# A change to a kernel

A Trainium2 kernel in raw Bass. Each change is traced through the code before it is run; then its result is given, and at the end why.

## The inputs

From the reference program:

~~~python
D_MODEL = 1024
BATCH = 1
SEQ = 256
DEPTH = 2
PLE_DIM = 256
SC_WIDTH = 512
SC_CONV = 3
GLA_HEADS = 4
GLA_DK = 64
GLA_DV = 128
GLA_GATE_RANK = 16
GLA_TAU = 16.0
GLA_CHUNK = 64
MLA_HEADS = 4
MLA_NOPE = 128
MLA_ROPE = 64
MLA_V = 128
MLA_Q_RANK = 256
MLA_KV_RANK = 128
ROPE_THETA = 10000.0
Q_BLOCK = 128
N_GROUPS = 8
EXPERTS_PER_GROUP = 8
N_EXPERTS = N_GROUPS * EXPERTS_PER_GROUP
TOP_K = 2
EXPERT_HIDDEN = 256
MOE_BLOCK = 128
DN_ALPHA = (2 * DEPTH) ** 0.25
DN_BETA = (8 * DEPTH) ** -0.25
LN_EPS = 1e-5
RMS_EPS = 1e-6
GLA_QK = GLA_HEADS * GLA_DK
GLA_VW = GLA_HEADS * GLA_DV
MLA_QK = MLA_NOPE + MLA_ROPE
MLA_VW = MLA_HEADS * MLA_V
IN_SPLIT_SIZES = (SC_WIDTH, SC_WIDTH, SC_WIDTH,
                  GLA_QK, GLA_QK, GLA_VW, GLA_GATE_RANK, GLA_VW,
                  MLA_Q_RANK, MLA_KV_RANK, MLA_ROPE,
                  D_MODEL, D_MODEL, D_MODEL)
BR_WIDTH = SC_WIDTH + GLA_VW + MLA_VW
kernel_name = "hybrid_conv_gla_mla_hmoe_deepnorm"
~~~

The reference program's inputs, by name, type and shape:

~~~text
x: float32 [1, 256, 1024]
p: float32 [2, 1, 256, 256]
positions: int32 [1, 256]
ln0_g: float32 [1024]
ln0_b: float32 [1024]
w_in: float32 [2, 1024, 6608]
w_conv: float32 [2, 3, 512]
w_gla_gate: float32 [2, 16, 256]
b_gla_gate: float32 [2, 256]
gla_norm_g: float32 [2, 128]
mla_q_norm_g: float32 [2, 256]
mla_kv_norm_g: float32 [2, 128]
w_uq: float32 [2, 256, 768]
w_ukv: float32 [2, 128, 1024]
w_br: float32 [2, 1536, 1024]
w_o: float32 [2, 1024, 1024]
ln1_g: float32 [2, 1024]
ln1_b: float32 [2, 1024]
w_grp: float32 [2, 1024, 8]
b_grp: float32 [2, 8]
w_exp: float32 [2, 1024, 8, 8]
b_exp: float32 [2, 8, 8]
w_gate: float32 [2, 64, 1024, 256]
w_up: float32 [2, 64, 1024, 256]
w_down: float32 [2, 64, 256, 1024]
ln2_g: float32 [2, 1024]
ln2_b: float32 [2, 1024]
w_ple_gate: float32 [2, 1024, 1024]
b_ple_gate: float32 [2, 1024]
w_ple_up: float32 [2, 256, 1024]
ln3_g: float32 [2, 1024]
ln3_b: float32 [2, 1024]
~~~

## The kernel

This version passes the check below. Parts that the changes do not touch are left out, as marked.

~~~python
from contextlib import ExitStack
import numpy as np
import concourse.bass as bass
from concourse import mybir
F32 = mybir.dt.float32
I32 = mybir.dt.int32
U32 = mybir.dt.uint32
ALU = mybir.AluOpType
ACT = mybir.ActivationFunctionType
AX = mybir.AxisListType
D, SEQ, DEPTH, PLE = 1024, 256, 2, 256
T, K = SEQ // 128, D // 128
# ... lines 13 to 15 left out
MH, NOPE, ROPE, MV, QR, KVR = 4, 128, 64, 128, 256, 128
NG, EPG, NE, HID = 8, 8, 64, 256
ALPHA = float((2 * DEPTH) ** 0.25)
LN_EPS, RMS_EPS = 1e-5, 1e-6
SCALE = float((NOPE + ROPE) ** -0.5)
NLG = NG + NE
C_B, C_C, C_X = 0, SC, 2 * SC
C_QK = 3 * SC
C_V = C_QK + 2 * GH * DK
C_LR = C_V + GH * DV
C_R = C_LR + LR
C_LAT = C_R + GH * DV
LAT = QR + KVR + ROPE
C_GATE = C_LAT + LAT
RING = 12
SLOT = 2048
GROUPS = NE // 4
OVER = 16
ALLG = GROUPS + OVER // 4
ROUND = 2
JOBS = ["xT0_lo", "xT0_hi", "xT1_lo", "xT1_hi", "lat", "grP", "gqk", "vecT", "glr", "z", "latT", "krT", "gvQ",
        "gvR", "qn", "qr", "kn", "vv", "ktT", "ab", "qrT", "AT", "sc0", "kv0", "kv2", "sc1", "cxP", "cxQ", "pT0", "pT1",
        "glao", "uT", "yc", "none", "none"]
DVE_STEPS = ["xs_rv_ready", "first_r", "ws_rv_ready", "vg_ready", "rs_ready", "xs_cx_ready", "ws_cx_ready", "t2_cx_ready",
             "t4_cx_ready", "u_ready", "asg0_ready", "x1_half", "gmax_ready", "dtop_ready", "asg_ready"]
BRANCHES = ("a", "c", "b")
BROW = {"a": 0, "b": 1, "c": 2}
for _b in BRANCHES:
    JOBS += [f"gate_{_b}P", f"gate_{_b}Q", f"br_{_b}0", f"br_{_b}1"]
    if _b == "a":
        JOBS += ["ybT"]
JOBS += ["mT0_lo", "mT0_hi", "mT1_lo", "mT1_hi", "wo00", "wo01", "wo10", "wo11", "x1T0_lo", "x1T0_hi", "none", "none", "logit0", "x1T1_lo", "x1T1_hi", "none",
         "none", "rank", "none", "none", "none", "none", "acc0", "acc1"]
JOBS += ["pu0", "pTr", "x2T0_hi", "pu1", "pg00", "x2T0_lo", "x2T1_hi", "pg10", "none", "x2T1_lo", "pg11", "none",
         "none", "pg01", "none", "none"]
assert len(JOBS) % 4 == 0
JOBS_OF = [len([j for j in JOBS[p::4] if j != "none"]) for p in range(4)]
UNITS = ["lat0", "lat1", "gr0", "gr1", "gqk0", "gqk1", "gv0", "gv1", "uq", "ukv", "ab0", "ab1", "ac0", "ac1",
         "ax0", "ax1"]
for _b in BRANCHES:
    UNITS += [f"gate_{_b}00", f"gate_{_b}10", f"gate_{_b}11", f"gate_{_b}01", f"wbr_{_b}0", f"wbr_{_b}1"]
UNITS += ["wo_00", "wo_01", "wo_10", "wo_11", "ln1"]
MOE0 = len(UNITS)
MOE_UNITS = ALLG * 12
TAIL = ["p", "pup", "pgw00", "pgw01", "pgw10", "pgw11", "bple", "ln2", "ln3"]
TAIL0 = MOE0 + MOE_UNITS
PER_LAYER = TAIL0 + len(TAIL)
OVERG = OVER // 4
MID = GROUPS // 2
LAST_DOWN = range(MOE0 + 12 * (ALLG - 1) + 8, MOE0 + 12 * ALLG)
SIG, MERGED, EARLY, LATE, XSLOT = RING + 1, RING, RING + 2, RING + 8, RING + 9
SLOTS = RING + 10
def split_runs(slots):
    runs, n = [], 0
    for end in (4, 8, 10, 12):
        while n < end:
            m, step = n + 1, None
            while m < end and XSLOT not in (slots[m - 1], slots[m]) and (slots[m] < RING) == (slots[n] < RING):
                d = slots[m] - slots[m - 1]
                if d <= 0 or step not in (None, d):
                    break
                step, m = d, m + 1
            runs.append((n, m))
            n = m
# ... lines 80 to 85 left out
    for L in range(DEPTH):
# ... lines 87 to 125 left out
def build(nc, a):
    ctx = ExitStack()
    with ctx:
        def sb(name, shape, dt=F32):
            return ctx.enter_context(nc.sbuf_tensor(name, shape, dt))
        def sem(name):
            return ctx.enter_context(nc.semaphore(name))
# ... lines 133 to 138 left out
        tri = sb("tri", [128, 128])
        ones = sb("ones", [128, 128])
# ... lines 141 to 251 left out
        NR = 4 * (ALLG + 1)
        rankx = v2(area(T * NR), T, NR)
# ... lines 254 to 258 left out
        cnt = v2(area(NE), NE)
# ... lines 260 to 269 left out
        asg = pads[:, 1296:1424].rearrange("p (t n) -> p t n", t=T)
# ... lines 271 to 298 left out
            "bcum_ready exps_ready gla_in_ready ktF_ready qr_ready "
            "ya_ready max0_ready exp0_ready "
            "soft0_ready max1_ready exp1_ready soft1_ready o_squares "
            "xp0_ready xp_ready gexp_ready etop_ready over_ready table_ready "
            "alpha_ready acc_begun router_sums_ready "
            "first_rv silu_ready_rs cs_ready ang_ready").split()}
        dve_steps = sem("dve_steps")
        for n in DVE_STEPS:
            ev[n] = dve_steps
        ws_ready, xs_ready = sem("weight_sums"), sem("x_sums")
        rv_full, rv_read = sem("rv_products"), sem("rv_products_read")
        cx_full, cx_read = sem("cx_products"), sem("cx_products_read")
        product_full, product_read = sem("product_full"), sem("product_read")
        branch_full, branch_read = sem("branch_products"), sem("branch_products_read")
        branch_ws, ys_ready = sem("branch_weight_sums"), sem("y_sums")
        sig_ready = sem("sig_ready")
        gate_summed, merged_ready = sem("gate_summed"), sem("merged_ready")
        sig_used, pgs_sig = sem("sig_used"), sem("ple_sigmoid")
        P_ready, gathered, xg_a, xg_d = sem("P_ready"), sem("gathered"), sem("xg_by_act"), sem("xg_by_dve")
        pwt_full, pwt_ready = sem("pwt_full"), sem("pwt_ready")
        h_full, silu_ready, h_ready = sem("h_full"), sem("silu_ready"), sem("h_ready")
        ht_full, ht_ready = sem("ht_full"), sem("ht_ready")
        y_low, y_full, y_ready, y_high = sem("y_low_full"), sem("y_full"), sem("y_ready"), sem("y_high")
        combined, last_parts = sem("combined"), sem("last_down_third_quarter")
        last_quarter, low_combined = sem("last_down_quarter"), sem("low_combined")
        out_done = sem("out_done")
        last_half, out_half = sem("last_half"), sem("out_half")
        last_low = sem("last_product_low")
        passed = sem("waits_passed")
        power_in, power_out = sem("power_in"), sem("power_out")
        eps_added, mixed = sem("eps_added"), sem("mixed")
        first_rank, second_logits, first_P = sem("first_rank"), sem("second_logits"), sem("first_P")
# ... lines 331 to 336 stand in the diff
        def job(name):
            n = JOBS.index(name)
            return n % 4, len([j for j in JOBS[n % 4:n:4] if j != "none"])
        def pair(name):
            p = job(name)[0]
            return ps[:, 2 * p:2 * p + 2, :].rearrange("p a b -> p (a b)")
        def half(name, i):
            return ps[:, 2 * job(name)[0] + i, :]
        def place(h):
            return 2 * (h % 2) + h // 2
        def block_of(t, h):
            return 4 * (h % 2) + 2 * t + h // 2
        def wait_full(eng, name, L):
            p, i = job(name)
            eng.wait_ge(full[p], L * JOBS_OF[p] + (i + 1))
        def wait_free(eng, name, L):
            p, i = job(name)
            eng.wait_ge(free[p], L * JOBS_OF[p] + (i + 1))
        def wait_read(eng, name, L):
            p, i = job(name)
            eng.wait_ge(free[p], L * JOBS_OF[p] + (i + 2))
        def unit_pos(name):
            return UNITS.index(name) if name in UNITS else TAIL0 + TAIL.index(name)
        def slot_ap(i):
            if i < RING:
                return ring[:, i, :]
            if i == XSLOT:
                return x.rearrange("p t d -> p (t d)")
            o = slot0 + SLOT * (i - RING)
            return S[:, o:o + SLOT]
        def run_ap(slots):
# ... lines 368 to 370 left out
            if slots[0] == XSLOT:
                return slot_ap(XSLOT).unsqueeze(1)
# ... lines 373 to 398 left out
            def link(self, ins):
                self.c += 1
                ins.then_inc(self.s, 1)
                self.eng.wait_ge(self.s, self.base + self.c)
        def xT_turn(L, rnd, t):
            return 6 * L + 2 * rnd + t + 1
        def power(L, what, t=0):
# ... lines 406 to 409 left out
        def _(sp):
# ... lines 411 to 413 left out
            def wait_slot(q, L):
# ... lines 415 to 417 left out
                elif slot == XSLOT:
                    once(sp, "xp_ready", L)
                    once(sp, "acc_begun", L)
                elif slot == SIG:
                    sp.wait_ge(sig_used, 6 * L + 6)
                elif slot == MERGED:
                    wait_full(sp, "mT1_hi", L)
                elif slot in (EARLY + 1, EARLY + 2):
                    sp.wait_ge(sig_used, 6 * L + 6)
                elif slot == EARLY + 5:
                    wait_full(sp, "ybT", L)
                elif slot >= RING:
# ... lines 430 to 436 left out
            def small_loads(L):
# ... lines 438 to 444 left out
                sp.dma_start(gnorm[:, :], a["gla_norm_g"][L:L + 1, :].to_broadcast([128, DV])).then_inc(small, 16)
# ... lines 446 to 451 left out
                sp.dma_start(br[:, 0:NG], a["b_grp"][L:L + 1, :].to_broadcast([128, NG])).then_inc(small, 16)
                sp.dma_start(br[:, NG:NLG], a["b_exp"][L:L + 1, :].to_broadcast([128, NE])).then_inc(small, 16)
# ... lines 454 to 458 left out
            for L in range(DEPTH):
                for q, name in enumerate(UNITS):
                    if q == 4:
                        if L == 0:
                            sp.dma_start(slot_ap(PLAN[0]["carried"]), a["ln0"].rearrange("g d -> (g d)").unsqueeze(0)
                                         .to_broadcast([128, 2 * D])).then_inc(landed[PLAN[0]["carried"]], 16)
# ... lines 465 to 467 left out
                    elif name[:-1] in starts:
                        rows_unit(q, L, a["w_in"], 512 * int(name[-1]), 4, starts[name[:-1]], 512)
                    elif name == "uq":
                        rows_unit(q, L, a["w_uq"], 0, 2, 0, MH * (NOPE + ROPE))
                    elif name == "ukv":
                        rows_unit(q, L, a["w_ukv"], 0, 1, 0, MH * (NOPE + MV))
                    elif name.startswith("gate_"):
                        c0 = C_GATE + D * BROW[name[5]] + 512 * int(name[6])
                        rows_unit(q, L, a["w_in"], 512 * int(name[7]), 4, c0, 512)
                    elif name.startswith("wbr_"):
                        rows_unit(q, L, a["w_br"], 512 * BROW[name[4]], 4, 512 * int(name[5]), 512)
                    elif name.startswith("wo_"):
                        rows_unit(q, L, a["w_o"], 512 * int(name[4]), 4, 512 * int(name[3]), 512)
                    elif name == "ln1":
                        issue(q, L, a["ln1"][L:L + 1, :, :].rearrange("l g d -> l (g d)")
                              .to_broadcast([128, 2 * D]), slot_ap(PLAN[L]["slots"][q]))
# ... lines 484 to 494 left out
                def load_part(m, part, g=None, skipped=0):
# ... lines 496 to 500 left out
                    for n in part:
# ... lines 502 to 504 left out
                        elif n == n0:
# ... lines 506 to 550 left out
                for i, name in enumerate(TAIL):
                    q = TAIL0 + i
                    if name in ("ln2", "ln3"):
                        issue(q, L, a[name][L:L + 1, :, :].rearrange("l g d -> l (g d)")
                              .to_broadcast([128, 2 * D]), slot_ap(PLAN[L]["slots"][q]))
                    elif name == "p":
                        rows_unit(q, L, a["p"], 0, T, 0, PLE)
                    elif name == "pup":
                        rows_unit(q, L, a["w_ple_up"], 0, 2, 0, D)
                    elif name.startswith("pgw"):
                        rows_unit(q, L, a["w_ple_gate"], 512 * int(name[4]), 4, 512 * int(name[3]), 512)
                    elif name == "bple":
                        issue(q, L, a["b_ple_gate"][L:L + 1, :].to_broadcast([128, D]),
# ... lines 564 to 571 left out
        def _(pool):
# ... lines 573 to 590 left out
            pool.memset(ones[:, :], 1.0)
            pool.memset(tri[:, :], 1.0)
# ... lines 593 to 607 left out
            pool.affine_select(out=tri[:, :], in_=tri[:, :], compare_op=ALU.is_gt, fill=0.0, base=0,
# ... lines 609 to 627 left out
        def _(pe):
            mm = pe.matmul
            def start_job(name, L):
                wait_free(pe, name, L)
            def end_job(name, ins):
                ins.then_inc(full[job(name)[0]], 1)
            def fm(name, units, L, nk=K, rhs=None, release=True):
# ... lines 635 to 640 left out
                for m in range(4):
                    for k in range(nk):
                        ins = mm(out[:, m * SEQ:m * SEQ + SEQ], w[k // per][:, k % per, m * 128:m * 128 + 128],
# ... lines 644 to 649 left out
            def tm_tile(name, units, L, ncols, t):
# ... lines 651 to 653 left out
                for k in range(K):
# ... lines 655 to 660 left out
                    ins = mm(half(name, t)[:, 0:ncols], xT[:, k, 128 * t:128 * t + 128], w[k // 4][:, k % 4, :],
# ... lines 662 to 677 left out
            def product(out, lhsT, rhs, more=False, signal=None):
                last = lhsT.shape[1] - 1
                for k in range(last + 1):
                    ins = mm(out, lhsT[:, k, :], rhs[:, k, :], start=(k == 0 and not more), stop=(k == last),
                             skip_group_check=True)
# ... lines 683 to 691 left out
            def keep_clock(out, n):
                for _ in range(n):
                    mm(out, ident[:, :], ident[:, :].unsqueeze(1).to_broadcast([128, out.shape[1], 128]), start=True, stop=True)
# ... lines 695 to 712 left out
            def tm_quarter(name, unit_names, lhsT, L, t, n, between=None):
                start_job(name, L)
                for k in range(K):
# ... lines 716 to 719 left out
                    ins = mm(half(name, 0), lhsT[:, k, 128 * t:128 * t + 128], w[:, k % 4, :],
# ... lines 721 to 734 left out
            for L in range(DEPTH):
# ... lines 736 to 756 left out
                for k in range(K):
                    j, n = k % 4, (LR if k == K - 1 else 32)
                    ins = mm(pair("glr")[32 * j:32 * j + n, 0:SEQ], wl[:, LR * k:LR * k + n], xT[:, k, :],
# ... lines 760 to 772 left out
                for i in range(2):
                    ins = mm(pair("z")[:, i * SEQ:i * SEQ + SEQ], wgg[:, i * 128:i * 128 + 128], glrT,
# ... lines 775 to 802 left out
                for h in range(MH):
                    for k in range(2):
                        ins = mm(pair("qn")[:, h * SEQ:h * SEQ + SEQ], wuq[:, k, h, 0:NOPE], cqT[:, k, :],
# ... lines 806 to 811 left out
                for t in range(T):
                    for k in range(2):
                        ins = mm(half("qr", t)[:, 0:MH * ROPE], cqT[:, k, 128 * t:128 * t + 128],
# ... lines 815 to 819 left out
                for h in range(MH):
                    ins = mm(pair("kn")[:, h * SEQ:h * SEQ + SEQ], wukv[:, h, 0:NOPE], ckvT, start=True, stop=True)
                end_job("kn", ins)
                start_job("vv", L)
                for t in range(T):
                    ins = mm(half("vv", t), ckvT[:, 128 * t:128 * t + 128], wukv[:, :, NOPE:NOPE + MV],
# ... lines 826 to 837 left out
                end_job("ktT", mm(half("ktT", 1)[:, 0:2 * NLG], ones[:, :], router_sums, start=True, stop=True))
# ... lines 839 to 851 left out
                for t in range(T):
                    for h in range(GH):
                        o, rows_of_h = block_of(t, h) * 128, slice(64 * (h % 2), 64 * (h % 2) + 64)
                        ins = mm(pair("AT")[:, o:o + 128], ke[rows_of_h, h // 2, 128 * t:128 * t + 128],
                                 qpad[rows_of_h, h, 128 * t:128 * t + 128], start=True, stop=True)
                end_job("AT", ins)
                def scores(name, t, nkeys):
                    start_job(name, L)
                    for h in range(MH):
                        o = (h // 2) * nkeys
                        mm(half(name, h % 2)[:, o:o + nkeys], qnT[:, h, 128 * t:128 * t + 128], knT[:, h, 0:nkeys],
                           start=(h < 2), stop=False, skip_group_check=True)
                    for h in range(MH):
                        o, rows_of_h = (h // 2) * nkeys, slice(64 * (h % 2), 64 * (h % 2) + 64)
                        ins = mm(half(name, h % 2)[:, o:o + nkeys], qrT[rows_of_h, h // 2, 128 * t:128 * t + 128],
                                 krT[rows_of_h, h % 2, 0:nkeys], start=False, stop=True, skip_group_check=True)
# ... lines 868 to 873 left out
                def increments(name, chunks):
                    start_job(name, L)
                    for c in chunks:
                        p0, t = 64 * (c % 2), c // 2
                        for i in range(2):
                            ins = mm(half(name, c % 2)[:, i * 256:i * 256 + 256], kt[p0:p0 + 64, t, i, :],
# ... lines 880 to 922 left out
                for t in range(T):
                    for h in range(GH):
                        mm(half("glao", t)[:, h * 128:h * 128 + 128], ATm[:, block_of(t, h), :], vg[:, t, h * 128:h * 128 + 128],
                           start=(h == 0), stop=False, skip_group_check=True)
                for h in range(GH):
                    for c in (1, 2, 3):
                        t, p0 = c // 2, 64 * (c % 2)
                        ins = mm(half("glao", t)[p0:p0 + 64, h * 128:h * 128 + 128], qpad[:, h, 64 * c:64 * c + 64],
                                 St[:, c - 1, h // 2, (h % 2) * 128:(h % 2) * 128 + 128],
                                 start=False, stop=True, skip_group_check=True)
# ... lines 933 to 944 left out
                for h in range(MH):
                    o = h * SEQ
                    ins = mm(pair("yc")[:, o:o + SEQ], vm[:, 0, h * 128:h * 128 + 128], pT0[:, h, :],
                             start=True, stop=True, skip_group_check=True)
                    if h == 0:
                        flush(ins)
                    ins = mm(pair("yc")[:, o + 128:o + 256], vm[:, 1, h * 128:h * 128 + 128], pT1[:, h, :],
                             start=False, stop=True, skip_group_check=True)
# ... lines 953 to 1048 left out
                wait_read(pe, "mT0_lo", L)
                tm_quarter("wo00", wo, xT, L, 0, 0, {3: lambda: wait_read(pe, "mT0_hi", L)})
                merged_transposes(1, 0)
                merged_transposes(1, 1)
                tm_quarter("wo01", wo, xT, L, 0, 1)
                wait_xT("mT", L, 1)
                def mixed_transposes(t, n):
                    name = f"x1T{t}_{('lo', 'hi')[n]}"
                    start_job(name, L)
                    pe.wait_ge(mixed, 5 * L + 2 * t + n + 1)
                    for kk in range(4):
                        k = 4 * n + kk
                        ins = pe.transpose(half(name, 0)[:, kk * 128:kk * 128 + 128],
                                           x[:, t, k * 128:k * 128 + 128], ident[:, :])
                        if kk == 0:
                            flush(ins)
                    end_job(name, ins)
                def last_transposes(i):
                    if i == 0:
                        start_job("x1T1_hi", L)
                    pe.wait_ge(mixed, 5 * L + 4 + i)
                    for kk in (2 * i, 2 * i + 1):
                        ins = pe.transpose(half("x1T1_hi", i)[:, kk * 128:kk * 128 + 128],
                                           x[:, 1, 512 + kk * 128:640 + kk * 128], ident[:, :])
                    if i == 0:
                        ins.then_inc(x1T_low, 1)
                    else:
                        end_job("x1T1_hi", ins)
                def logits(t, n):
                    if (t, n) != (1, 1):
                        wait_read(pe, f"x1T{t}_{('lo', 'hi')[n]}", L)
                    if (t, n) == (0, 0):
                        start_job("logit0", L)
                    out = half("logit0", 0) if t == 0 else half("rank", 1)
                    for k in range(4 * n, 4 * n + 4):
                        if (t, k) == (1, 4):
                            pe.wait_ge(x1T_low, 2 * L + 2)
                        elif (t, k) == (1, 6):
                            wait_read(pe, "x1T1_hi", L)
                        ins = mm(out[:, 0:NLG], x1T_of[t][:, k, :], wr[:, k, :], start=(k == 0), stop=(k == K - 1))
                        if k == 0:
                            flush(ins)
                    if (t, n) == (0, 1):
                        end_job("logit0", ins)
                    elif n == 1:
                        ins.then_inc(second_logits, 1)
                def rank_of_first_tile():
                    start_job("rank", L)
# ... lines 1097 to 1104 stand in the diff
                tm_quarter("wo10", wo, xT, L, 1, 0, {3: first_tile_mixed})
                pe_release(2)
                logits(0, 0)
                logits(0, 1)
                def last_output_product():
                    start_job("wo11", L)
                    w = [unit(un, L).rearrange("p (k n) -> p k n", k=4) for un in wo[2:4]]
                    for i in range(2):
                        c = slice(256 * i, 256 * i + 256)
                        for k in range(K):
                            ins = mm(half("wo11", i)[:, c], xT[:, k, 128:256], w[k // 4][:, k % 4, c],
                                     start=(k == 0), stop=(k == K - 1), skip_group_check=True)
                            if (i, k) == (0, 0):
# ... lines 1118 to 1129 stand in the diff
                def begin_acc(t, part=0):
                    if part == 0:
                        start_job(f"acc{t}", L)
                    if t == 0:
                        pe.wait_ge(xfinal, xT_turn(L, 1, t))
                    for n in range(2):
                        if t == 1 and n != part:
                            continue
                        if (t, n) == (1, 0):
                            once(pe, "x1_half", L)
                        ins = mm(half(f"acc{t}", n), alpha_ident, x[:, t, 512 * n:512 * n + 512],
                                 start=True, stop=True, skip_group_check=True)
# ... lines 1142 to 1149 stand in the diff
                def gather_of_first_tile():
                    wait_read(pe, "logit0", L)
                    pe.wait_ge(x_ready, xT_turn(L, 1, 1) + 1)
                    pe.wait_ge(first_P, L + 1)
                    once(pe, "xp0_ready", L)
                    for k in range(K):
                        mm(ps[:, k // 4, (k % 4) * 128:(k % 4) * 128 + 128], xT[:, k, 0:128], Psel[0][:, 0, :],
                           start=(k % 4 == 0), stop=False, skip_group_check=True)
                def gather_of_second_tile(c):
                    pe.wait_ge(P_ready, c)
                    once(pe, "xp_ready", L)
                    for k in range(K):
                        ins = mm(ps[:, k // 4, (k % 4) * 128:(k % 4) * 128 + 128], xT[:, k, 128:256], Psel[0][:, 1, :],
                                 start=False, stop=True, skip_group_check=True)
                        if k == 3:
                            ins.then_inc(gathered_low, 1)
                    ins.then_inc(gathered, 1)
                gather_of_first_tile()
                keep_clock(ps[:, 7, :].rearrange("p (a n) -> p a n", a=4), IDLE["router"])
                begin_acc(1, 0)
                pe_release(1)
                pe.wait_ge(xfinal, xT_turn(L, 1, 1))
                pe.sem_inc(ring_free, pending[0])
# ... lines 1173 to 1181 stand in the diff
                    n0, n1 = run_of(L, s, n)
                    if n == n0:
                        turn = 16 * PLAN[L][count][q]
                        each = 16 * (n1 - n0 if count == "over" else 1) * (1 if n < 10 else 2)
                        pe.wait_ge(arrived[leader_of(L, s, n)], turn if isinstance(step, int) else step * each + turn)
                    return slot_ap(PLAN[L]["slots"][q])
                def gather(c, pb):
                    pe.wait_ge(P_ready, c)
                    for k in range(K):
                        for t in range(T):
                            ins = mm(ps[:, k // 4, (k % 4) * 128:(k % 4) * 128 + 128], xT[:, k, 128 * t:128 * t + 128],
                                     Psel[pb][:, t, :], start=(t == 0), stop=(t == T - 1))
                        if k == 3:
                            ins.then_inc(gathered_low, 1)
                    ins.then_inc(gathered, 1)
                def gather_taken(c):
                    pe.wait_ge(xg_a, c)
                    pe.wait_ge(xg_d, c)
                def gate_up(s, arrived, count, step=0, first=False, between=None, taken=None):
                    for i in range(2):
                        w = [slot_of(s, 4 * i + j, arrived, count, step).rearrange("p (k n) -> p k n", k=K)
                             for j in range(4)]
                        for k in range(K):
                            if taken is not None and i == 0 and k % 4 == 0:
                                pe.wait_ge(xg_a if k == 0 else xg_d, taken)
                            for j in range(4):
                                ins = mm(ps[32 * j:32 * j + 32, 2, i * 256:i * 256 + 256],
                                         xgT[:, k, 32 * j:32 * j + 32], w[j][:, k, :],
# ... lines 1210 to 1232 left out
                def down(s, arrived, count, step=0, parted=False):
# ... lines 1234 to 1240 left out
                    for n, cc in order:
# ... lines 1242 to 1245 left out
                        elif parted and cc == 1:
                            pe.wait_ge((last_parts, last_quarter)[n], 64 * (L + 1))
                        for j in range(4):
                            ins = mm(ps[32 * j:32 * j + 32, n, :], hT[:, cc, 32 * j:32 * j + 32],
                                     w[j][:, cc, n * 512:n * 512 + 512], start=(cc == 0), stop=(cc == 1),
                                     skip_group_check=parted)
# ... lines 1252 to 1255 left out
                def combination(t, n):
                    return mm(half(f"acc{t}", n), PwT[:, 128 * t:128 * t + 128], ysb[:, n * 512:n * 512 + 512],
                              start=False, stop=True, skip_group_check=True)
# ... lines 1259 to 1269 left out
                def last_combine(c):
# ... lines 1271 to 1276 left out
                    end_job("acc0", combination(0, 1))
                    end_job("acc1", combination(1, 1))
# ... lines 1279 to 1287 left out
                def section(s0, ends):
# ... lines 1289 to 1303 left out
                    if first:
                        gather_of_second_tile(c0 + 1)
                        wait_read(pe, "rank", L)
# ... lines 1307 to 1344 left out
                def ple_up(n, t):
# ... lines 1346 to 1348 left out
                    for k in range(2):
                        ins = mm(half(f"pu{n}", t), pT[:, k, 128 * t:128 * t + 128],
# ... lines 1351 to 1370 left out
                def last_quarter_in_eighths():
                    start_job("pg11", L)
                    w = [unit(un, L).rearrange("p (k n) -> p k n", k=4) for un in pgw[2:4]]
                    for c in (slice(0, 256), slice(256, 512)):
                        for k in range(K):
                            ins = mm(half("pg11", c.start // 256)[:, c], xT[:, k, 128:256], w[k // 4][:, k % 4, c],
                                     start=(k == 0), stop=(k == K - 1), skip_group_check=True)
# ... lines 1378 to 1386 left out
        def _(act):
            ch = Chain(act, act_chain)
            link = ch.link
            def done(name, ins):
                ins.then_inc(free[job(name)[0]], 1)
            def copy_out(name, L, dst, src):
                wait_full(act, name, L)
                done(name, act.copy(dst, src))
# ... lines 1395 to 1402 left out
            def xT_low(prefix, L, t, gb):
# ... lines 1404 to 1413 left out
                else:
                    done(name, ins)
# ... lines 1416 to 1421 left out
            for L in range(DEPTH):
# ... lines 1423 to 1437 left out
                done("gqk", ins)
# ... lines 1439 to 1448 left out
                done("latT", ins)
# ... lines 1450 to 1484 left out
                for n, b in enumerate(BRANCHES):
# ... lines 1486 to 1488 left out
                    done(f"gate_{b}P", act.activation(sig[:, 0, 0, :], half(f"gate_{b}P", 0), ACT.Sigmoid))
# ... lines 1490 to 1508 left out
                wait_full(act, "logit0", L)
# ... lines 1510 to 1512 left out
                wait_read(act, "logit0", L)
                act.copy(pair("logit0"), unit("ln1", L)[:, 0:D]).then_inc(gain_ready, 1)
                mixed_copy(1, 0)
                act.wait_ge(x1T_low, 2 * L + 1)
                act.copy(x1T_of[1][:, 4:6, :], half("x1T1_hi", 0)[:, 0:256].rearrange("p (k n) -> p k n", k=2)).then_inc(x1T_low, 1)
                copy_out("x1T1_hi", L, x1T_of[1][:, 6:8, :], half("x1T1_hi", 1)[:, 256:512].rearrange("p (k n) -> p k n", k=2))
                act.wait_ge(second_logits, L + 1)
# ... lines 1520 to 1594 left out
        def _(dve):
            ch = Chain(dve, dve_chain)
            link = ch.link
            def done(name, ins):
                ins.then_inc(free[job(name)[0]], 1)
# ... lines 1600 to 1622 left out
            def xT_high(prefix, L, t, gb):
# ... lines 1624 to 1629 left out
                done(name, ins)
# ... lines 1631 to 1666 left out
            for L in range(DEPTH):
# ... lines 1668 to 1692 left out
                done("lat", ins)
# ... lines 1694 to 1729 left out
                done("vecT", dve.tensor_copy(vecT[:, :], pair("vecT")[:, 0:65]))
# ... lines 1731 to 1735 left out
                done("z", ins)
# ... lines 1737 to 1744 left out
                for i in range(2):
                    for c in range(4):
                        o = slice(64 * c, 64 * c + 64)
                        ins = dve.tensor_tensor_scan(bcum[:, i, o], ones[:, 0:64], zb[:, i, o], 0.0, ALU.mult, ALU.add)
# ... lines 1749 to 1754 left out
                link(dve.tensor_tensor(wr_bias, wr, vecT[:, 25:33].unsqueeze(2).to_broadcast([128, K, NLG]), ALU.mult))
                dve.tensor_reduce(router_sums[:, 0:NLG], wr_bias.rearrange("p k n -> p n k"), AX.X, ALU.add)
                link(dve.tensor_tensor(wr, wr, vecT[:, 17:25].unsqueeze(2).to_broadcast([128, K, NLG]), ALU.mult))
# ... lines 1758 to 1781 left out
                for t in range(T):
                    q1, q2 = qv[:, t, :, 0:32], qv[:, t, :, 32:64]
                    cb = cos[:, t, :].unsqueeze(1).to_broadcast([128, MH, 32])
                    sbb = sin[:, t, :].unsqueeze(1).to_broadcast([128, MH, 32])
# ... lines 1786 to 1789 left out
                done("qr", ins)
# ... lines 1791 to 1796 left out
                done("vv", ins)
# ... lines 1798 to 1801 left out
                ins = dve.scalar_tensor_tensor(wr, sums[:, NLG:2 * NLG].unsqueeze(1).to_broadcast([128, K, NLG]),
                                               -1.0 / D, wr, ALU.mult, ALU.add)
                done("ktT", ins)
# ... lines 1805 to 1819 left out
                ins = dve.copy_predicated(ATm[:, :, :],
                                          gmask[:, :].unsqueeze(1).to_broadcast([128, T * GH, 128]),
                                          pair("AT").rearrange("p (a n) -> p a n", n=128))
                done("AT", ins)
                def mask_and_max(t, name, sct, n):
# ... lines 1825 to 1830 left out
                    ins = dve.tensor_tensor(dst[:, :, :, n - 128:n], src[:, :, :, n - 128:n],
                                            smask[:, :].unsqueeze(1).unsqueeze(1).to_broadcast([128, 2, 2, 128]), ALU.add)
                    done(name, ins)
# ... lines 1834 to 1848 left out
                for c in (1, 2):
# ... lines 1850 to 1855 left out
                    if c == 1:
                        done("kv0", ins)
                        wait_read(dve, "kv0", L)
                    else:
                        done("kv2", ins)
# ... lines 1861 to 1880 left out
                def weight_sum(n, b, i):
# ... lines 1882 to 1888 left out
                    elif i == 1:
                        wait_unit(dve, f"gate_{b}00", L)
                        ins = dve.tensor_tensor(t2, w12, w11, ALU.add)
                    elif i == 2:
# ... lines 1893 to 1927 left out
                def norm_gain():
                    once(dve, "silu_ready_rs", L)
                    link(dve.tensor_tensor(rs.rearrange("p t h n -> p (t h) n"), rs.rearrange("p t h n -> p (t h) n"),
                                           gnorm[:, :].unsqueeze(1).to_broadcast([128, T * GH, DV]), ALU.mult))
                def attention_out():
# ... lines 1933 to 1939 left out
                    done("glao", ins)
# ... lines 1941 to 1947 left out
                def branch_weight_sum(n, b, i):
# ... lines 1949 to 1953 left out
                    elif i == 1:
                        wait_unit(dve, f"wbr_{b}0", L)
                        ins = dve.tensor_tensor(t2_branch, w12, w11, ALU.add)
                    elif i == 2:
# ... lines 1958 to 1974 left out
                def merged_high(t):
                    wait_full(dve, f"mT{t}_hi", L)
                    done(f"mT{t}_hi", dve.tensor_copy(xT[:, 4:8, 128 * t:128 * t + 128],
                                                      half(f"mT{t}_hi", 0).rearrange("p (k n) -> p k n", k=4)))
                def branch_out(n, b):
# ... lines 1980 to 1987 left out
                    def merge(t, h, value, of=None):
# ... lines 1989 to 1992 left out
                        else:
                            done(of, ins)
# ... lines 1995 to 2032 left out
                    done(f"br_{b}1", ins)
# ... lines 2034 to 2044 left out
                for n, b in enumerate(BRANCHES):
# ... lines 2046 to 2064 left out
                    elif n == 1:
# ... lines 2066 to 2076 left out
                    done(f"gate_{b}Q", ins)
# ... lines 2078 to 2092 left out
                def last_residual(i):
# ... lines 2094 to 2096 left out
                    else:
                        wait_full(dve, "wo11", L)
                    ins = dve.scalar_tensor_tensor(x[:, 1, o], x[:, 1, o], ALPHA, half("wo11", i)[:, c], ALU.mult, ALU.add)
                    ins.then_inc(mixed, 1)
                    dve.wait_ge(mixed, 5 * L + 4 + i)
                    if i == 1:
                        alone_inc(free[job("wo11")[0]])
# ... lines 2104 to 2106 left out
                def centre_and_gain(t):
# ... lines 2108 to 2112 left out
                    if t == 1:
                        dve.wait_ge(gain_ready, L + 1)
                        gain = pair("logit0")
# ... lines 2116 to 2132 left out
                def select(t):
                    dve.wait_ge(power_out, power(L, "ln1", t))
                    if t == 0:
                        wait_full(dve, "logit0", L)
                        done("logit0", dve.scalar_tensor_tensor(lg[:, 0, :], half("logit0", 0)[:, 0:NLG], rstd[:, 0:1],
                                                                br[:, :], ALU.mult, ALU.add))
                        wait_read(dve, "logit0", L)
                    else:
                        dve.wait_ge(second_logits, L + 1)
                        link(dve.scalar_tensor_tensor(lg[:, 1, :], half("rank", 1)[:, 0:NLG], rstd[:, 1:2],
                                                      br[:, :], ALU.mult, ALU.add))
                    alone(dve)
                    signalled("gmax_ready", t, dve.max(rt[:, t, 0:8], lg[:, t, 0:NG]))
                    link(dve.max_index(idx[:, t, :], rt[:, t, 0:8], lg[:, t, 0:NG]))
                    link(dve.tensor_copy(rt[:, t, 20:21], idx[:, t, 0:1]))
                    link(dve.tensor_scalar(rt[:, t, 32:40], iota[:, 0:NG], rt[:, t, 20:21], OTHER_GROUP,
                                           ALU.not_equal, ALU.mult))
                    o = by_group[:, t, :]
                    link(dve.tensor_tensor(o.rearrange("p (g e) -> p g e", e=EPG),
                                           lg[:, t, NG:NLG].rearrange("p (g e) -> p g e", e=EPG),
                                           rt[:, t, 32:40].unsqueeze(2).to_broadcast([128, NG, EPG]), ALU.add))
                    alone(dve)
                    signalled("dtop_ready", t, dve.max(rt[:, t, 8:16], o))
                    alone(dve)
                    link(dve.max_index(idx[:, 2 + t, :], rt[:, t, 8:16], o))
                    link(dve.tensor_copy(rt[:, t, 25:27], idx[:, 2 + t, 0:2]))
                    link(dve.tensor_scalar(asg[:, t, :], iota[:, :], rt[:, t, 25:26], None, ALU.is_equal))
                    ins = dve.scalar_tensor_tensor(asg[:, t, :], iota[:, :], rt[:, t, 26:27], asg[:, t, :],
# ... lines 2161 to 2170 stand in the diff
                def one_hot(t, col, pb):
                    o = Psel[pb][:, t, :].rearrange("p (j r) -> p j r", j=4)
                    iota_b = iota[:, 0:32].unsqueeze(1).to_broadcast([128, 4, 32])
                    return dve.tensor_tensor(o, rankx[:, t, col].unsqueeze(2).to_broadcast([128, 4, 32]), iota_b,
                                             ALU.is_equal)
                residual(0, 0)
                residual(0, 1)
                moments(0)
                centre_and_gain(0)
                scale_and_bias(0)
                residual(1, 0)
                select(0)
                once(dve, "asg0_ready", L)
                rank(0)
                one_hot(0, slice(0, 4), 0).then_inc(first_P, 1)
                last_residual(0)
                last_residual(1)
                dve.bn_aggr(mv[:, 1, :], st6.rearrange("p t h s -> p (t h) s")).then_inc(power_in, 1)
                centre_and_gain(1)
                scale_and_bias(1)
                select(1)
# ... lines 2192 to 2198 stand in the diff
                dve.wait_ge(P_ready, L * ALLG + 1)
                def build_P(col, pb, n):
                    for t in range(T):
                        ins = one_hot(t, col, pb)
                    ins.then_inc(P_ready, 1)
                    dve.wait_ge(P_ready, n)
                def weigh_P(col, pb):
                    for t in range(T):
                        ins = dve.tensor_tensor(Pw[pb][:, t, :].rearrange("p (j r) -> p j r", j=4),
                                                Psel[pb][:, t, :].rearrange("p (j r) -> p j r", j=4),
                                                wx[:, t, col].unsqueeze(2).to_broadcast([128, 4, 32]), ALU.mult)
                    ins.then_inc(weights_ready, 1)
                once(dve, "etop_ready", L)
                once(dve, "gexp_ready", L)
                link(dve.scalar_tensor_tensor(rt[:, :, 23:24], rt[:, :, 19:20], 1.0, rt[:, :, 17:18], ALU.add, ALU.mult))
                link(dve.reciprocal(rt[:, :, 23:24], rt[:, :, 23:24]))
                link(dve.tensor_tensor(rt[:, :, 24:25], rt[:, :, 23:24], rt[:, :, 19:20], ALU.mult))
                for t in range(T):
                    dve.tensor_scalar(wx[:, t, 0:NE], iota[:, :], rt[:, t, 25:26], rt[:, t, 23:24], ALU.is_equal, ALU.mult)
                    ins = dve.tensor_scalar(PwT[:, 64 * t:64 * t + 64], iota[:, :], rt[:, t, 26:27], rt[:, t, 24:25],
                                            ALU.is_equal, ALU.mult)
                link(ins)
                link(dve.tensor_tensor(wx[:, :, 0:NE], wx[:, :, 0:NE], PwT[:, 0:128].rearrange("p (t e) -> p t e", t=2), ALU.add))
                weigh_P(slice(0, 4), 0)
                def table():
                    i16 = iota[:, 0:OVER].unsqueeze(2).to_broadcast([128, OVER, NE])
                    def over_e(ap):
                        return ap.unsqueeze(1).to_broadcast([128, OVER, NE])
                    link(dve.tensor_tensor_scan(cum, ones[:, 0:NE], nov, 0.0, ALU.mult, ALU.add))
# ... lines 2228 to 2234 left out
                    link(dve.tensor_tensor(big[0], over_e(iota[:, :]),
                                           ov[:, 0, :].unsqueeze(2).to_broadcast([128, OVER, NE]), ALU.is_equal))
                    for t in range(T):
                        link(dve.tensor_tensor(big[1], big[0], over_e(rankx[:, t, 0:NE]), ALU.mult))
                        link(dve.tensor_reduce(rankx[:, t, NE:NE + OVER], big[1], AX.X, ALU.add))
                        dve.tensor_tensor(rankx[:, t, NE:NE + OVER], rankx[:, t, NE:NE + OVER], ov[:, 2, :],
# ... lines 2241 to 2256 left out
                def count_overfull():
                    link(dve.tensor_scalar(nov, cnt, 32.0, None, ALU.is_gt))
                    for m in range(2, 8):
                        link(dve.scalar_tensor_tensor(nov, cnt, 32.0 * m, nov, ALU.is_gt, ALU.add))
# ... lines 2261 to 2340 left out
                def ple(t, n, stats=True):
                    o, name = slice(512 * n, 512 * n + 512), f"pg{t}{n}"
                    wait_full(dve, name, L)
                    done(name, dve.tensor_tensor(pgs[:, n, t, :], half(name, 0), unit("bple", L)[:, o], ALU.add))
# ... lines 2345 to 2349 left out
                def last_ple():
                    for i in range(2):
# ... lines 2352 to 2361 left out
                        else:
                            done("pg11", ins)
# ... lines 2364 to 2425 left out
~~~

## The check

Each version is built for the chip and then run in the instruction-level simulator with its race detector on. The run must end, and the outputs must be finite and agree with the reference within bounds. A version can fail by a data race, a semaphore race, a deadlock, NaN or inf, wrong values, a read of memory that it has not written, or a refusal by the build. The simulator fills memory that was never written with NaN and refuses most reads of bytes that still belong to an earlier tile.

## Change 1, to the kernel above

~~~diff
--- before.py
+++ after.py
@@ -331,6 +331,7 @@
         gathered_low = sem("gathered_low")
         first_half, first_evicted, last_gain = sem("first_x_low_normalised"), sem("first_xT_evicted"), sem("last_gain_in_psum")
         wo_low, gain_ready, x1T_low = sem("last_output_low"), sem("gain_in_psum"), sem("x1T_first_copied")
+        second_rank = sem("second_rank")
         weights_ready = sem("weights_ready")
         def bank(p, i=0):
             return 2 * (p % 4) + i
@@ -1097,8 +1098,8 @@
                     once(pe, "asg0_ready", L)
                     r = half("rank", 0)
                     mm(r[:, 0:NE], tri[:, :], asg[:, 0, :], start=True, stop=True, skip_group_check=True)
-                    mm(r[:, NE:3 * NE], ones[:, :], asg[:, 0, :].unsqueeze(1).to_broadcast([128, 2, NE]),
-                       start=False, stop=False, skip_group_check=True).then_inc(first_rank, 1)
+                    mm(r[:, NE:2 * NE], ones[:, :], asg[:, 0, :], start=False, stop=False,
+                       skip_group_check=True).then_inc(first_rank, 1)
                 def first_tile_mixed():
                     mixed_transposes(0, 0)
                     mixed_transposes(0, 1)
@@ -1118,12 +1119,8 @@
                                 flush(ins)
                             if (i, k) == (0, K - 1):
                                 ins.then_inc(wo_low, 1)
-                            if (i, k) == (0, 5):
-                                mixed_transposes(1, 0)
-                            elif (i, k) == (1, 2):
+                            if (i, k) == (1, 2):
                                 rank_of_first_tile()
-                            elif (i, k) == (1, 6):
-                                last_transposes(0)
                     end_job("wo11", ins)
                 last_output_product()
                 pe_release(2)
@@ -1142,8 +1139,10 @@
                         if (t, n) == (0, 0):
                             flush(ins)
                     return ins
+                mixed_transposes(1, 0)
+                last_transposes(0)
+                last_transposes(1)
                 logits(1, 0)
-                last_transposes(1)
                 logits(1, 1)
                 once(pe, "alpha_ready", L)
                 begin_acc(0)
@@ -1173,9 +1172,11 @@
                 pending[0] = 0
                 once(pe, "asg_ready", L)
                 r = half("rank", 0)
-                mm(r[:, NE:2 * NE], tri[:, :], asg[:, 1, :], start=False, stop=True, skip_group_check=True)
-                end_job("rank", mm(r[:, 2 * NE:3 * NE], ones[:, :], asg[:, 1, :], start=False, stop=True,
-                                   skip_group_check=True))
+                mm(r[:, NE:2 * NE], tri[:, :], asg[:, 1, :], start=False, stop=True,
+                   skip_group_check=True).then_inc(second_rank, 1)
+                counts = half("rank", 1)[:, 256:256 + NE]
+                mm(counts, ones[:, :], asg[:, 0, :], start=True, stop=False, skip_group_check=True)
+                end_job("rank", mm(counts, ones[:, :], asg[:, 1, :], start=False, stop=True, skip_group_check=True))
                 begin_acc(1, 1).then_inc(ev["acc_begun"], 1)
                 def slot_of(s, n, arrived, count, step):
                     q = MOE0 + 12 * s + n
@@ -2161,10 +2162,7 @@
                                                    ALU.is_equal, ALU.add)
                     signal(("asg0_ready", "asg_ready")[t], ins)
                 def rank(t):
-                    if t == 0:
-                        dve.wait_ge(first_rank, L + 1)
-                    else:
-                        wait_full(dve, "rank", L)
+                    dve.wait_ge((first_rank, second_rank)[t], L + 1)
                     link(dve.scalar_tensor_tensor(rankx[:, t, 0:NE], half("rank", 0)[:, t * NE:t * NE + NE], 1.0,
                                                   asg[:, t, :], ALU.add, ALU.mult))
                     link(dve.tensor_scalar(rankx[:, t, 0:NE], rankx[:, t, 0:NE], 1.0, None, ALU.subtract))
@@ -2192,7 +2190,8 @@
                 once(dve, "asg_ready", L)
                 rank(1)
                 one_hot(1, slice(0, 4), 0).then_inc(P_ready, 1)
-                done("rank", dve.tensor_copy(cnt, half("rank", 0)[:, 2 * NE:3 * NE]))
+                wait_full(dve, "rank", L)
+                done("rank", dve.tensor_copy(cnt, half("rank", 1)[:, 256:256 + NE]))
                 dve.memset(rankx[:, :, NE + OVER:NR], -1.0)
                 dve.memset(wx[:, :, NE + OVER:NR], 0.0)
                 wait_read(dve, "rank", L)
~~~

### Trace

1. Hunks in order.
 - a: a new semaphore `second_rank`.
 - b: in `rank_of_first_tile`, the `ones` product on `asg[:, 0, :]` narrows from `r[:, NE:3 * NE]` to `r[:, NE:2 * NE]`, still raising `first_rank`.
 - c: in `last_output_product`, the calls `mixed_transposes(1, 0)` at (0, 5) and `last_transposes(0)` at (1, 6) go; `rank_of_first_tile()` at (1, 2) stays.
 - d: after `begin_acc` is defined, `mixed_transposes(1, 0)`, `last_transposes(0)`, `last_transposes(1)` run before `logits(1, 0)`.
 - e: the second rank product raises `second_rank`; two count products go to `half("rank", 1)[:, 256:320]`, the second ending job "rank".
 - f: DVE `rank(t)` waits on `first_rank` or `second_rank`.
 - g: DVE waits for the full job, then copies `cnt` from the new place.

2. Banks of the jobs concerned. Counting `JOBS`: the first three lines hold 35 names (30 up to "pT1", then "glao", "uT", "yc", "none", "none"). Branch a adds 5 (40), c adds 4 (44), b adds 4 (48). So "mT0_lo" is 48, "wo00" 52, "wo01" 53, "wo10" 54, "wo11" 55, "x1T0_lo" 56, "x1T0_hi" 57, two nones, "logit0" 60, "x1T1_lo" 61, "x1T1_hi" 62, nones at 63 and 64, "rank" 65, four nones, "acc0" 70, "acc1" 71. With n % 4: "x1T1_lo" and "rank" are both p = 1 (banks 2 and 3), "x1T1_hi" and "acc0" p = 2, "wo11" and "acc1" p = 3, "logit0" p = 0.

3. Hunk b and bank 2. The first product has `start=True` on columns 0 to 63, which clears the bits of the bank. The second, without start, writes columns 64 to 127. Does it add to stale data? The Trainium skill's PSUM page states that a matmul without `first_mm` overwrites where the bit is clear, so these columns receive the counts of tile 0. The later `tri` product on `asg[:, 1, :]` adds there, which gives the rank of tile 1 with tile 0's offset. The sum is right. Closed by `start=False` after the cleared bank.

4. Hunk e and bank 3. The second tile's logits lie in `half("rank", 1)[:, 0:NLG]`, columns 0 to 71. The counts take 256 to 319, inside the 512 fp32 of a bank. `start=True` clears bits, not data. Could DVE still be reading the logits? PE first passes `once(pe, "asg_ready", L)`, which DVE raises at the end of `select(1)`, after its linked read of the logits. The pair of count products is start, then accumulate, into one region. What ACT does after its wait on `second_logits` is left out, so nothing is concluded on that.

5. Hunks f and g. `rank(1)` reads bank 2 columns 64 to 127 after `second_rank` reaches L + 1, one increment a layer, attached to the matmul itself. While DVE reads bank 2, PE writes bank 3, a different bank. The copy of `cnt` follows `wait_full(dve, "rank", L)`, and the job is ended by the last count product. `done("rank", ...)` is still one increment of `free[1]`. These waits close.

6. Hunk c, the removed call. Which waits went with `mixed_transposes(1, 0)`? It is job "x1T1_lo": `start_job(name, L)`, a wait on `mixed`, four transposes, `end_job`. ACT takes it in `mixed_copy(1, 0)`. It stood at (0, 5), before `rank_of_first_tile()` at (1, 2); now it stands behind the whole of `last_output_product()`. The question is whether "rank" can start before "x1T1_lo" on pair 1.

7. The numbers on `free[1]`. `start_job` is `wait_free(pe, name, L)`, that is `free[p] >= L * JOBS_OF[p] + (i + 1)`, while `wait_read` asks for i + 2. A finished job i therefore leaves i + 2, and the start of job i requires that job i − 1 was released. Pair 1 has indices 1, 5, ..., 61 before 65: 16 entries, of which index 33 is "none". So "rank" has i = 15 and "x1T1_lo" i = 14. At L = 0, `start_job("rank", L)` waits for `free[1] >= 16`. With "x1T0_hi" (i = 13) released, the count is 15. Only the release of "x1T1_lo" makes it 16.

8. Who could still give that increment? The release of "x1T1_lo" comes after its full signal, which is `end_job` in `mixed_transposes(1, 0)` on PE. That call is now issued after `last_output_product()`. The wait of "rank" is issued inside that function, in the loop at i = 1, k = 2, on the same PE stream. A wait in the stream is not passed by later PE work: the skill's TensorE page says only LDWEIGHTS are pulled ahead, with MATMULs kept in program order, and the transposes are matmuls behind a wait that stops the stream.

9. Could another engine free it? The prefix runs first: `residual(1, 0)` is on DVE before `select(0)`, so `mixed` would allow the transposes, but they are not issued. DVE does `select(0)`, raises "asg0_ready", and in `rank(0)` waits `first_rank >= 1`. `first_rank` comes from the matmul behind PE's blocked `start_job("rank")`. ACT reaches `mixed_copy(1, 0)`, which needs the full signal of "x1T1_lo" from PE. Each of the three is held by PE, and PE by ACT's release. The cycle is closed: PE waits for `free[1]` 16, held at 15.

10. Is the start wait met by a surplus increment? The lines that set `free` initially are left out, but `wait_read` at i + 2 for a finished job fixes the initial value at 1; a larger value would let every `wait_read` pass a job early. The printed `done` helpers add 1 per job. No surplus is shown.

11. Hunk d beyond that. The remaining order would be consistent: `last_transposes(0)` needs `mixed` at 5L + 4, from `last_residual(0)`, whose low product is signalled by `wo_low`; `logits(1, 1)` comes after both transposes. It is never reached in layer 0, since DVE also stands at `rank(0)` before `last_residual(0)`.

12. Weighing. The rank arithmetic, the bank 3 counts and the new semaphore close. The fault is the start of "rank" on pair 1 ahead of "x1T1_lo", which precedes it in the job order and is issued later by the same engine. It holds on every schedule, in the first layer, and before any of the new accesses in hunks e to g. Forecast: the kernel stops in a deadlock with PE at the start of job "rank", DVE at `first_rank` and ACT at the full signal of "x1T1_lo".

Verdict before the run: it deadlocks (chance of passing: 3 in 100).

### Result

The version deadlocked.

~~~text
DeadlockException: Deadlock detected!
simulate(): machine quiescent with 19 timeline(s) still parked — deadlock:
  core 0 I-1813: parked on SemWait { wait: SyncWait { sync_type: semaphore, id: 232, ant_name: Some("power_in"), wait_mode: sem_ge_imm, wait_value: Some(4), wait_reg: None }, receive_overhead_ns: 35 }
  core 0 I-195: parked on SemWait { wait: SyncWait { sync_type: semaphore, id: 140, ant_name: Some("ring_free"), wait_mode: sem_ge_imm, wait_value: Some(38), wait_reg: None }, receive_overhead_ns: 0 }
  core 0 I-2557: parked on SemWait { wait: SyncWait { sync_type: semaphore, id: 105, ant_name: Some("job_free1"), wait_mode: sem_ge_imm, wait_value: Some(16), wait_reg: None }, receive_overhead_ns: 12 }
  core 0 I-6334: parked on SemWait { wait: SyncWait { sync_type: semaphore, id: 101, ant_name: Some("job_full1"), wait_mode: sem_ge_imm, wait_value: Some(15), wait_reg: None }, receive_overhead_ns: 8 }
[cut]
~~~

## Trying a fix

Steps 7 to 9 found this fault: `job_free1` parked at 16 is PE's `start_job("rank", L)`, and `job_full1` parked at 15 is the wait for "x1T1_lo", whose transposes PE issues later. A repair can put them back in job order. Moving `rank_of_first_tile()` behind them, but before `last_transposes(0)`, keeps the undivided transposes of the change.

~~~diff
--- before.py
+++ after.py
@@ -1120,6 +1120,4 @@
                             if (i, k) == (0, K - 1):
                                 ins.then_inc(wo_low, 1)
-                            if (i, k) == (1, 2):
-                                rank_of_first_tile()
                     end_job("wo11", ins)
                 last_output_product()
@@ -1141,4 +1139,5 @@
                     return ins
                 mixed_transposes(1, 0)
+                rank_of_first_tile()
                 last_transposes(0)
                 last_transposes(1)
~~~

`residual(1, 0)` precedes `select(0)` on DVE, so the transposes can run and ACT can release "x1T1_lo", bringing `free[1]` to 16. The rank product then frees DVE for `last_residual(0)`, which `last_transposes(0)` needs; placed after that call it would deadlock again. The new risks are a left-out wait that relied on the old place, and ACT's left-out work on bank 3 after `second_logits`, now shared with the counts. Both look unlikely. Chance of passing: 86 in 100.

The patched version passed the check.

The pass confirms that the order "x1T1_lo", "rank", `last_transposes(0)` runs through with the right values; it was not run on a chip. The patch cures the fault. It gives up the issue of the first tile's rank products inside `last_output_product`; putting `mixed_transposes(1, 0)` back at (0, 5) would also restore the job order (not run). That ACT releases "x1T1_lo" and that `residual(1, 0)` raises `mixed` rested on left-out lines.

## Why change 1 failed

The rule is in the code: `start_job` asks `free[p]` for the release of the job before it on its pair in `JOBS`, so one engine must issue the jobs of a pair in table order. In the passing kernel the call at (0, 5), ahead of (1, 2), kept that order. A chip would hang too (not run): the Trainium skill's hang guide names an unsatisfiable set of semaphore waits as a cause.

The trace in hindsight. The forecast of a deadlock was right: the printed messages show the waits of PE and ACT that it named, while DVE's wait on `first_rank` is not among the printed lines. Steps 7 and 8 decided it. Step 3's "The sum is right" is false for the order as issued, and step 12 repeats it: the "x1T1_lo" transposes stood between the first tile's rank products and the second's, and they write columns 0 to 511 of the same bank 2, so tile 0's counts in columns 64 to 127 would not have lasted. The trace missed that overwrite, which the stop hid. In the patched version the transposes come first, so the sum holds there, and that run passed with the counts of step 4 in place. Steps 9 and 11 rested on left-out lines, the bodies of `mixed_copy` and `residual` and the start of `last_residual`; step 10 inferred the starting value 1, which the parked pair of waits supports.

To carry over. When a call that opens a numbered job is moved on an in-order engine, list the jobs of that bank pair in table order and check that the issue order still matches, since each start waits for the release of its predecessor.
